# A change to a kernel

A Trainium2 kernel in raw Bass. Each change is traced through the code before it is run; then its result is given, and at the end why.

## The inputs

From the reference program:

~~~python
D_MODEL = 1024
BATCH = 1
SEQ = 512
DEPTH = 1
GROUP_HEADS = 4
HEAD_DIM = 64
GROUP_WIDTH = GROUP_HEADS * HEAD_DIM
N_GROUPS = 4
D_MIX = N_GROUPS * GROUP_WIDTH
IN_SIZES = (GROUP_WIDTH, GROUP_WIDTH, GROUP_WIDTH, GROUP_WIDTH, GROUP_HEADS, GROUP_HEADS, GROUP_WIDTH, GROUP_WIDTH, GROUP_WIDTH, GROUP_WIDTH, GROUP_WIDTH, GROUP_WIDTH, GROUP_WIDTH, GROUP_WIDTH, GROUP_WIDTH, GROUP_WIDTH)
N_IN = sum(IN_SIZES)
MLSTM_F_OFFSET = 4 * GROUP_WIDTH + GROUP_HEADS
MLSTM_CHUNK = 64
HGRN_CHUNK = 64
SCONV_WIDTH = 3
MOBA_BLOCK = 256
MOBA_TOPK = 3
MOBA_QCHUNK = 32
REL_BUCKETS = 32
REL_MAX_DIST = 128
N_MEM = 256
CROSS_HEADS = 4
CROSS_HEAD_DIM = 128
CROSS_WIDTH = CROSS_HEADS * CROSS_HEAD_DIM
D_FF = 2816
FFN_CONV_WIDTH = 3
RMS_EPS = 1e-6
NEG_BIG = -1e30
DEPTH_2 = 2
A_Q_HEADS = 8
A_KV_HEADS = 2
A_GROUP = A_Q_HEADS // A_KV_HEADS
A_WINDOW = 128
A_BLOCK = 128
B_HEADS = 8
GRID_W = 64
NA_KH = 8
NA_KW = 16
RET_HEADS = 8
RET_DK = D_MODEL // RET_HEADS
RET_CHUNK = 128
def setup_inputs(seed=0):
    out = dict(first_inputs(seed))
    for name, value in second_inputs(seed + 1).items():
        if name != "x":
            out[name + "_2"] = value
    return out
def setup_inputs(seed=0):
    import zlib
    import numpy as np
    out = dict(_drawn_inputs(seed))
    spreads = {}
    factors = {'mlstm_norm': 3.037,
     'hgrn_norm': 2.92,
     'ffn_conv_b': 8.0,
     'attn_norm_e_2': 8.0,
     'q_norm_a_2': 8.0,
     'k_norm_a_2': 8.0,
     'sink_a_2': 6.083,
     'q_norm_b_2': 8.0,
     'k_norm_b_2': 8.0,
     'rpb_b_2': 8.0,
     'ret_norm_o_2': 4.645,
     'ret_gn_o_2': 8.0,
     'mlp_norm_2': 3.254}
    for name, (base, spread) in spreads.items():
        noise = np.random.default_rng([zlib.crc32(name.encode()), seed]).standard_normal(out[name].shape)
        drawn = base * np.exp(spread * noise) if base else spread * noise
        out[name] = jnp.asarray(drawn.astype(out[name].dtype))
    for name, factor in factors.items():
        out[name] = (out[name] * factor).astype(out[name].dtype)
    return out
~~~

## The kernel

This version passes the check below. Parts that the changes do not touch are left out, as marked.

~~~python
from contextlib import ExitStack
import numpy as np
import concourse.bass as bass
from concourse import mybir
F32 = mybir.dt.float32
F32R = mybir.dt.float32r
U32 = mybir.dt.uint32
ALU = mybir.AluOpType
ACT = mybir.ActivationFunctionType
AX_X = mybir.AxisListType.X
AX_XY = mybir.AxisListType.XY
P = 128
D = 1024
KT = D // P
N = 512
T = N // P
M = 256
HD = 64
G = 256
FF1 = 2816
NEG = -1.0e30
LEAST = -3.0e38
# ... lines 23 to 29 left out
U_EVEN_IN = 18
# ... lines 31 to 33 left out
KV_EARLY = 6
# ... lines 35 to 55 left out
FIRST = {}
_n = 0
for _name, _count in ORDER:
    FIRST[_name] = _n
    _n += _count
UNITS = _n
RING = 4
FILL_START, FILL_LEVELS, FILL_MLSTM = 3, (0, 1, 2, 3, 4, 5), 5
W_IN_P = 28
FIRST_BLOCKS = (22, 23, 24, 25, 20, 21, 26, 27)
LATER_BLOCKS = tuple(range(0, 20))
assert FILL_START + 2 * len(FILL_LEVELS) + FILL_MLSTM == len(LATER_BLOCKS)
PCOL = {}
# ... lines 69 to 75 left out
    PCOL[_name] = _c
    _c += _w
PARAMS = _c
# ... lines 79 to 123 left out
def build(nc, x_in, mem_in, w_in, par_in, con_in, moba_in, alibi_in, na_in, dist_in, out):
    with ExitStack() as ctx:
        def sb(name, shape, dt=F32):
            return ctx.enter_context(nc.sbuf_tensor(name, shape, dt))
        def sem(name):
            return ctx.enter_context(nc.semaphore(name))
        gemm_ps = ctx.enter_context(nc.psum_tensor("gemm_ps", [P, 2, N], F32))
        score_ps = ctx.enter_context(nc.psum_tensor("score_ps", [P, 2, N], F32))
        turn_ps = ctx.enter_context(nc.psum_tensor("turn_ps", [P, 2, N], F32))
        out_ps = ctx.enter_context(nc.psum_tensor("out_ps", [P, 2, N], F32))
        x = sb("x", [P, KT, N])
        xh = sb("xh", [P, KT, N], F32R)
        xl = sb("xl", [P, KT, N], F32R)
# ... lines 137 to 141 left out
        y_all = sb("y_all", [P, (KT + 1) * N])
        y = y_all[:, :].rearrange("p (b n) -> p b n", n=N)
        y_r = nc.alloc_sbuf_tensor_at("y_r", [P, KT * N], F32R, offset=y_at)
        par = sb("par", [P, PARAMS])
        con = sb("con", [P, CONSTS])
        eps = sb("eps", [P, 4])
        small = sb("small", [P, 64])
        sq = sb("sq", [P, 2, N])
        rstd = sb("rstd", [P, N])
        tmp = sb("tmp", [P, 2, N])
# ... lines 152 to 155 left out
        def region(first, blocks, dt=F32):
# ... lines 157 to 160 left out
        ident = c_("ident", P)
        ones = c_("ones", P)
        def p_(name, i, p0=0, p1=P):
            return par[p0:p1, PCOL[name] + i:PCOL[name] + i + 1]
        proj1 = region(0, W_IN_P)
        M_Q, M_K, M_V, M_O, C_B, C_C, C_H, A_Q, A_K, A_V, H_Q, H_F, H_I, H_G = range(0, W_IN_P, 2)
        edge = region(28, 4)
        conv_padded = arena[:, 24 * N:25 * N + 4]
        values1 = arena[:, 32 * N:34 * N].rearrange("p (t c) -> p t c", c=G)
# ... lines 170 to 173 left out
        moba_bias = region(8, 4)
# ... lines 175 to 179 left out
        E_AQ, E_AK, E_AV, E_BQ, E_BK, E_BV = 0, 4, 5, 6, 10, 14
        proj2 = region(0, U_EVEN_IN)
        values_a = arena[:, 18 * N:19 * N].rearrange("p (t c) -> p t c", c=P)
        values_b = arena[:, 19 * N:23 * N].rearrange("p (t c) -> p t c", c=4 * P)
        alibi = arena[:, 23 * N:29 * N].rearrange("p (h k) -> p h k", h=8)
        na_all = arena[:, 29 * N:43 * N]
        na_bias = [na_all[:, 0:8 * 256].rearrange("p (h k) -> p h k", h=8),
                   na_all[:, 8 * 256:8 * 640].rearrange("p (h k) -> p h k", h=8),
                   na_all[:, 8 * 640:8 * 896].rearrange("p (h k) -> p h k", h=8)]
        na_bias = [na_bias[0], na_bias[1], na_bias[1], na_bias[2]]
# ... lines 190 to 200 left out
        def memory_unit(u):
            return FIRST["memory0"] + u if u < KV_EARLY else FIRST["memory1"] + u - KV_EARLY
        def later_unit(i):
            return FIRST["in"] + 1 + len(FIRST_BLOCKS) + i
# ... lines 205 to 259 stand in the diff
        cross_v = arena[:, 13 * N:15 * N].rearrange("p (t c) -> p t c", c=N)
        mem_raw = arena[:, 20 * N:24 * N].rearrange("p (b m) -> p b m", m=M)
        mem_h = arena_r[:, 36 * N:40 * N].rearrange("p (b m) -> p b m", m=M)
        mem_l = arena_r[:, 0:4 * N].rearrange("p (b m) -> p b m", m=M)
# ... lines 264 to 283 left out
        dve_step = sem("dve_step")
# ... lines 285 to 298 left out
        values_free = sem("values_free")
        scores_ready = sem("scores_ready")
        scores_used = sem("scores_used")
        logits_ready = sem("logits_ready")
        exp_ready = sem("exp_ready")
        probs_ready = sem("probs_ready")
        probs_turned = sem("probs_turned")
        probs_copied = sem("probs_copied")
        keys_ready = sem("keys_ready")
        item_done = sem("item_done")
        high_ready = sem("high_ready")
        group_used = sem("group_used")
# ... lines 311 to 338 left out
            def take(s, by=1):
                taken[s] = taken.get(s, 0) + by
                eng.wait_ge(s, taken[s])
# ... lines 342 to 375 left out
        def _(pe):
            take, taken = counter(pe)
            meetings, blocks_split = [0], [0]
            def meet():
                meetings[0] += 1
                pe.drain().then_inc(at_pe, 1)
                pe.wait_ge(at_act, meetings[0])
                pe.wait_ge(at_dve, meetings[0])
# ... lines 384 to 397 left out
            def unit(n, h, l, nkt=KT, width=N):
                pe.wait_ge(unit_split, n + 1)
                if n >= 2:
                    pe.wait_ge(emptied, n - 1)
                products(n, nkt, h, l, width)
# ... lines 403 to 413 left out
            def units(n0, count, h, l, nkt=KT, width=N, fresh=False, summing=False):
                if fresh:
                    pe.wait_ge(unit_split, n0 + 1)
                    if n0 >= 2:
                        pe.wait_ge(emptied, n0 - 1)
# ... lines 419 to 463 left out
            def turn_values(blocks):
                for i, a in enumerate(blocks):
                    if i >= 2:
                        take(copied_v)
                    for t in range(a.shape[1] // P):
# ... lines 469 to 479 stand in the diff
                    take(probs_ready)
                    for c in range(it["nk"] // P):
                        m = pe.transpose(turn_ps[:, i % 2, c * P:(c + 1) * P], y[:, i % 3, c * P:(c + 1) * P],
                                         ident)
                    m.then_inc(probs_turned, 1)
                def values(i, it):
# ... lines 486 to 492 stand in the diff
                                      stop=(c == chunks - 1))
                    m.then_inc(item_done, 1)
                n = len(items)
                for i in range(n + 3):
                    if i < n:
                        scores(i, items[i])
                    if 2 <= i < n + 2:
# ... lines 500 to 509 stand in the diff
                                 values1[:, j, h * HD:(h + 1) * HD], w[:, j * N + j * P:(j + 1) * N], **flags)
            filled = [0]
            def fill(count=1):
                for _ in range(count):
                    unit(later_unit(filled[0]), xh, xl)
                    filled[0] += 1
            def mlstm():
# ... lines 517 to 525 left out
                for h in range(4):
                    w = weights[h % 2]
                    kb = (M_K if h % 2 else M_V) + h // 2
# ... lines 529 to 534 left out
                    for j in range(T + 2):
                        if j < T:
                            if h > 0 or j >= 2:
                                take(scores_used)
                            pe.matmul(score_ps[:, j % 2, j * P:N], proj1[:, kb, j * P:(j + 1) * P],
                                      proj1[:, M_Q + h // 2, j * P:N], start=True, stop=True).then_inc(scores_ready, 1)
# ... lines 541 to 551 left out
            def hgrn():
# ... lines 553 to 556 left out
                for b in range(2):
# ... lines 558 to 566 left out
                    for lev in range(len(LEVELS) + 1):
                        take(level_ready)
                        for s in range(2):
# ... lines 570 to 575 left out
                            m.then_inc(scores_ready, 1)
# ... lines 577 to 583 left out
            def retention(h, s):
                v0, v1 = (head_in[h % 2][:, b, :] for b in (2, 3))
                def scores(j):
                    for i, (kp, qp) in enumerate(((0, 0), (0, 1), (1, 0))):
                        m = pe.matmul(score_ps[:, j % 2, :], ret_qk[kp][:, 1, j * P:(j + 1) * P], ret_qk[qp][:, 0, :],
                                      start=(i == 0), stop=(i == 2))
                    m.then_inc(scores_ready, 1)
                def values(j):
                    take(weights_ready)
                    for c in range(2):
                        for i, (vp, wp) in enumerate(((0, 0), (0, 1), (1, 0))):
                            m = pe.matmul(out_ps[:, c, :], values_hl[vp][:, j, c * P:(c + 1) * P], ret_w[wp][:, j, :],
                                          start=(j == 0 and i == 0), stop=(j == T - 1 and i == 2))
                    if j == T - 1:
                        m.then_inc(weights_used, 1)
# ... lines 599 to 621 left out
                elif s == 4:
                    take(square_added)
                    pe.matmul(turn_ps[:, 0, :], ones, sq[:, 0, :], start=True, stop=True).then_inc(square_used, 1)
# ... lines 625 to 631 left out
            meet()
            for kt in range(KT):
                column_sum(kt, M, 1)
# ... lines 635 to 645 stand in the diff
            for u in range(KV_EARLY, 8):
                unit(memory_unit(u), mem_h, mem_l, width=M)
# ... lines 648 to 654 stand in the diff
                pe.wait_ge(emptied, n - 1)
                for i, o in enumerate((score_ps[:, n % 2, :], gemm_ps[:, n % 2, :])):
                    for kt in range(4):
# ... lines 658 to 660 left out
                        last = pe.matmul(o, wl[:, n % RING, w], xh[:, kt, :], start=False, stop=(kt == 3))
                last.then_inc(unit_done, 1)
# ... lines 663 to 668 left out
            units_summed(FIRST["fdown2"], *hidden[0], nkt=FF1_PARTS[2], fresh=True)
            units(FIRST["even_in"], 6, xh, xl, fresh=True, summing=True)
# ... lines 671 to 692 stand in the diff
            units(out + 2, KT - 2, xh, xl)
            added_sum()
# ... lines 695 to 730 left out
        def _(act):
            take, taken = counter(act)
            meetings, steps = [0], [0]
            def meet():
                meetings[0] += 1
                act.drain().then_inc(at_act, 1)
                act.wait_ge(at_pe, meetings[0])
                act.wait_ge(at_dve, meetings[0])
# ... lines 739 to 743 left out
            def raise_to(n):
                while raised[0] <= min(n, UNITS - 1):
                    k = raised[0]
                    act.wait_ge(unit_in[k % RING], 16 * (k // RING + 1))
                    if k >= RING:
                        act.wait_ge(unit_done, k + 1 - RING)
                    act.activation(wh[:, k % RING, :], raw[:, k % RING, :], ACT.Copy).then_inc(high_split, 1)
                    raised[0] += 1
            def squares(src, nb, width=N):
                for b in range(nb):
                    if b >= 2:
                        take(square_used)
                    act.activation(sq[:, b % 2, 0:width], src[b], ACT.Square).then_inc(square_ready, 1)
# ... lines 757 to 765 left out
            def high_and_square(src, gain, h, b, ready=None, width=N, base=None):
                if ready is not None:
                    ready(b)
                if h is not None:
                    act.activation(h[:, b, 0:width], src[:, b, 0:width], ACT.Copy,
                                   scale=p_(gain, b)).then_inc(high_made, 1)
# ... lines 772 to 776 left out
                act.activation(sq[:, b % 2, 0:width], src[:, b, 0:width],
                               ACT.Square).then_inc(square_ready if base is None else square_made, 1)
            def finish_norm(dst, width=N, bank=0):
                take(square_used, 2)
                act.activation(dst, turn_ps[:, bank, 0:width], ACT.Sqrt, bias=eps[:, 0:1],
                               scale=1.0 / D).then_inc(std_ready, 1)
            def stored(n0):
                def ready(b):
                    act.wait_ge(emptied, n0 + b + 1)
# ... lines 786 to 793 left out
            def head_norm(src):
                squares(src, len(src))
                act.activation(roots, turn_ps[:, 0, :], ACT.Sqrt, bias=eps[:, 0:1],
                               scale=1.0 / HD).then_inc(std_ready, 1)
            def copy_values(dst):
                for i, o in enumerate(dst):
                    take(turned_v)
# ... lines 801 to 820 stand in the diff
                    if whole:
                        act.activation(y[:, 5 + it["group"], :], out_ps[:, it["group"] % 2, :],
                                       ACT.Identity).then_inc(high_ready, 1)
                        return
                    o, a = xh[:, it["to"], :], out_ps[:, it["group"] % 2, :]
                    if it["turned"]:
                        o = o.rearrange("p (r c) -> p c r", r=8)
                        a = a.rearrange("p (c r) -> p c r", r=8)
# ... lines 829 to 846 stand in the diff
                act.wait_ge(emptied, n + 1)
                act.activation(proj1[:, b, :], proj1[:, b, :], ACT.Identity,
                               bias=p_("b_in", b)).then_inc(bias_added, 1)
# ... lines 850 to 854 left out
            def mlstm():
# ... lines 856 to 858 left out
                act.activation(gate_b[f, :], gate_a[f, :], ACT.Ln, bias=1.0).then_inc(gate_fun, 1)
                copy_values([values1[:, :, b * P:(b + 1) * P] for b in range(2)])
                act.drain().then_inc(values_free, 1)
                fill()
                take(cols_turned)
                act.activation(small[:, 32:48], turn_ps[:, 0, 0:16], ACT.Identity).then_inc(cols_ready, 1)
# ... lines 865 to 874 left out
                act.activation(gate_g[0:4, :], turn_ps[0:4, 1, :], ACT.Abs).then_inc(gate_fun, 1)
                for b in range(2):
                    step(act.activation(proj1[:, M_O + b, :], proj1[:, M_O + b, :], ACT.Sigmoid))
            def hgrn():
                first = [(FIRST["in"] + 1 + i, b) for i, b in enumerate(FIRST_BLOCKS)]
# ... lines 880 to 882 left out
                act.activation(small[:, 18:20], small[:, 16:18], ACT.Exp).then_inc(gate_fun, 1)
# ... lines 884 to 893 left out
                act.wait_ge(bias_added, len(first))
# ... lines 895 to 899 left out
                act.drain().then_inc(values_free, 1)
# ... lines 901 to 939 left out
            def retention(h, s):
# ... lines 941 to 951 left out
                elif s == 3:
# ... lines 953 to 956 left out
                    for c in range(2):
                        act.activation(sq[:, c, :], out_ps[:, c, :], ACT.Square).then_inc(square_made, 1)
                elif s == 4:
                    take(square_used)
                    take(square_added)
                    act.activation(rstd_r[:, :], turn_ps[:, 0, :], ACT.Sqrt, bias=eps[:, 1:2],
                                   scale=1.0 / G).then_inc(ret_std, 1)
                    if h + 1 < RH:
                        make_decay()
            def mlp(name, p):
                for b in range(FF2_PARTS[p]):
# ... lines 968 to 970 left out
                    act.activation(hidden[p % 2][0][:, b, :], sq[:, b % 2, :], ACT.Copy).then_inc(hidden_raw, 1)
# ... lines 972 to 975 left out
            def gated():
                b = 0
                for p in range(len(FF1_PARTS)):
                    for i in range(FF1_PARTS[p]):
                        take(conv_ready)
                        act.activation(sq[:, b % 2, :], tmp[:, b % 2, :], ACT.Silu,
                                       bias=p_("ffn_conv_b", b)).then_inc(hidden_raw, 1)
# ... lines 983 to 1004 left out
            finish_norm(mem_rstd, M, 1)
            head_norm([m[:, b, :] for m in (mixed, mixed_m) for b in range(2)])
            take(conv_done)
# ... lines 1008 to 1022 stand in the diff
                raise_to(FIRST["co"] + b // 2 + 3)
            prepare(y, None, None, crossed, added=True)
            prepare(x, "norm_ffn_pre", xh, lambda b: take(block_ready))
            gated()
            act.wait_ge(emptied, FIRST["fdown1"] + KT)
            act.dma_start(arena[:, 23 * N:29 * N], alibi_in).then_inc(layer_tables_in, 16)
            act.dma_start(na_all, na_in).then_inc(layer_tables_in, 16)
            prepare(y, None, None, stored(FIRST["fdown2"]), added=True)
# ... lines 1031 to 1045 stand in the diff
            for p in (1, 2, 3):
                mlp("m", p)
                raise_past(f"mdown{p - 1}")
# ... lines 1049 to 1053 left out
            act.activation(small[:, 32:48], small[:, 16:32], ACT.Ln, bias=1.0).then_inc(gate_fun, 1)
# ... lines 1055 to 1083 left out
        def _(dve):
            take, taken = counter(dve)
            meetings = [0]
            def meet():
                meetings[0] += 1
                dve.drain().then_inc(at_dve, 1)
                dve.wait_ge(at_pe, meetings[0])
                dve.wait_ge(at_act, meetings[0])
            def done(ins, s=dve_step):
                ins.then_inc(s, 1)
                take(s)
            def stt(o, a, scalar, b, op0, op1, s=dve_step):
                done(dve.scalar_tensor_tensor(out=o, in0=a, scalar=scalar, in1=b, op0=op0, op1=op1), s)
# ... lines 1097 to 1153 left out
            def store_one(n0, b, first):
                dve.wait_ge(unit_done, n0 + b + 1)
                ps = gemm_ps[:, (n0 + b) % 2, :]
# ... lines 1157 to 1160 left out
            def add(n0, gain=None, h=None, l=None):
                for b in range(KT):
                    dve.wait_ge(unit_done, n0 + b + 1)
                    done(dve.tensor_tensor(x[:, b, :], x[:, b, :], gemm_ps[:, (n0 + b) % 2, :], ALU.add), emptied)
                    if gain:
                        low(x, gain, h, l, b)
                        add_square(b)
# ... lines 1168 to 1197 stand in the diff
                        done(dve.memset(eps[:, 2:3], 0.0), group_used)
                        return
                    h, l, a = xh[:, it["to"], :], xl[:, it["to"], :], out_ps[:, it["group"] % 2, :]
                    if it["turned"]:
                        h, l = (v.rearrange("p (r c) -> p c r", r=8) for v in (h, l))
                        a = a.rearrange("p (c r) -> p c r", r=8)
                    done(dve.tensor_tensor(l, a, h.bitcast(F32), ALU.subtract), group_used)
                n = len(items)
                for i in range(n + 4):
                    if i < n:
                        logits(i, items[i])
                    if 1 <= i <= n:
                        divide(i - 1, items[i - 1])
                    if i >= 4 and items[i - 4]["last"]:
                        outputs(items[i - 4])
                    between(i)
                take(probs_turned, 3)
# ... lines 1215 to 1328 left out
                    def scores(lev):
                        mask = con[:, CCOL["level"] + lev * P:CCOL["level"] + (lev + 1) * P].bitcast(U32)
                        for s in range(2):
                            take(scores_ready)
                            done(dve.copy_predicated(
                                diagonal(s), mask.unsqueeze(1).broadcast_to([P, T, P]),
                                score_ps[:, s, :].rearrange("p (j c) -> p j c", c=P)), scores_used)
# ... lines 1336 to 1453 left out
            for b in range(KT):
                low(mem_raw, "mem_norm", mem_h, mem_l, b, dve_step, M)
            inverse(mem_rstd)
# ... lines 1457 to 1478 stand in the diff
            for b in range(KT):
                if b < 8 - KV_EARLY:
                    memory_scaled(KV_EARLY + b)
                add_normed("norm_mix_post", "norm_cross_pre", b)
            low(x, "norm_cross_pre", xh, xl, KT - 1)
            inverse()
# ... lines 1485 to 1491 stand in the diff
                dve.wait_ge(unit_done, n + 1)
                done(dve.tensor_copy(y[:, 2 * i, :], score_ps[:, n % 2, :]))
# ... lines 1494 to 1507 left out
            for b in range(6):
                scaled(FIRST["even_in"] + b, proj2[:, b, :])
# ... lines 1510 to 1533 stand in the diff
            mlp("m", 0)
            for p in (1, 2, 3):
# ... lines 1536 to 1604 left out
        heads = []
# ... lines 1606 to 1615 left out
    par = np.zeros((P, PARAMS), np.float32)
# ... lines 1617 to 1633 left out
    sink = inp["sink_a_2"][0][[0, 4, 1, 5, 2, 6, 3, 7]]
# ... lines 1635 to 1650 left out
    for t, lo, hi in ((0, 0, 2), (1, 0, 3), (3, 2, 4)):
# ... lines 1652 to 1683 left out
~~~

## The check

Each version is built for the chip and then run in the instruction-level simulator with its race detector on. The run must end, and the outputs must be finite and agree with the reference within bounds. A version can fail by a data race, a semaphore race, a deadlock, NaN or inf, wrong values, a read of memory that it has not written, or a refusal by the build. The simulator fills memory that was never written with NaN and refuses most reads of bytes that still belong to an earlier tile.

## Change 1, to the kernel above

~~~diff
--- before.py
+++ after.py
@@ -205,55 +205,38 @@
         def ret_unit(h):
             half = 0 if h in ODD_HEADS[0] else 1
             return FIRST[f"odd_in{half}"] + U_HEAD * (h - ODD_HEADS[half][0])
-        def attention_items(kind):
+        def cross_items():
+            return [dict(q=cross_q[:, b, t * P:(t + 1) * P], k=cross_k[:, b, :], nk=M,
+                         v=[cross_v[:, c, b * P:(b + 1) * P] for c in range(2)],
+                         tile=t, group=b, last=t == T - 1, first=t == 0, to=b)
+                    for b in range(4) for t in range(T)]
+        def pair_items(kind):
             items = []
-            if kind == "moba":
-                for b in range(2):
-                    for t in range(T):
-                        for s in range(2):
-                            nk = (t + 1) * P
-                            r = slice(s * HD, (s + 1) * HD)
-                            items.append(dict(
-                                q=proj1[:, A_Q + b, t * P:(t + 1) * P], k=proj1[:, (A_V if s == 0 else A_K) + b, 0:nk], nk=nk,
-                                bias=moba_bias[:, 2 * b + s, (3 - t) * P:4 * P], sink=None,
-                                v=[values1[:, c, (2 * b + s) * HD:(2 * b + s + 1) * HD] for c in range(t + 1)],
-                                rows=r, tile=t, group=b, last=t == T - 1 and s == 1, first=t == 0 and s == 0,
-                                to=4 + b, turned=False))
-            elif kind == "cross":
-                for b in range(4):
-                    for t in range(T):
-                        items.append(dict(
-                            q=cross_q[:, b, t * P:(t + 1) * P], k=cross_k[:, b, :], nk=M, bias=None,
-                            sink=None, v=[cross_v[:, c, b * P:(b + 1) * P] for c in range(2)],
-                            rows=slice(0, P), tile=t, group=b, last=t == T - 1, first=t == 0, to=b, turned=False))
-            elif kind == "window":
-                for b in range(4):
-                    for t in range(T):
-                        lo, hi = max(t - 1, 0), min(t + 2, T)
-                        for s in range(2):
-                            r = slice(s * HD, (s + 1) * HD)
-                            items.append(dict(
-                                q=proj2[:, E_AQ + b, t * P:(t + 1) * P], k=proj2[:, E_AV if s == 0 else E_AK, lo * P:hi * P],
-                                nk=(hi - lo) * P, bias=alibi[:, 2 * b + s, (lo - t + 1) * P:(hi - t + 1) * P],
-                                sink=p_("sink", 2 * b + s),
-                                v=[values_a[:, c, s * HD:(s + 1) * HD] for c in range(lo, hi)],
-                                rows=r, tile=t, group=b, last=t == T - 1 and s == 1, first=t == 0 and s == 0,
-                                to=b, turned=False))
-            else:
-                for b in range(4):
-                    for t in range(T):
-                        lo, hi = max(t - 1, 0), min(t + 2, T)
-                        for s in range(2):
-                            r = slice(s * HD, (s + 1) * HD)
-                            items.append(dict(
-                                q=proj2[:, E_BQ + b, t * P:(t + 1) * P],
-                                k=proj2[:, (E_BV if s == 0 else E_BK) + b, lo * P:hi * P],
-                                nk=(hi - lo) * P, bias=na_bias[t][:, 2 * b + s, :],
-                                sink=None,
-                                v=[values_b[:, c, (2 * b + s) * HD:(2 * b + s + 1) * HD] for c in range(lo, hi)],
-                                rows=r, tile=t, group=b, last=t == T - 1 and s == 1, first=t == 0 and s == 0,
-                                to=4 + b, turned=True))
+            for b in range(2 if kind == "moba" else 4):
+                for t in range(T):
+                    lo, hi = (0, t + 1) if kind == "moba" else (max(t - 1, 0), min(t + 2, T))
+                    qs, ks = slice(t * P, (t + 1) * P), slice(lo * P, hi * P)
+                    it = dict(nk=(hi - lo) * P, tile=t, group=b, last=t == T - 1, first=t == 0, turned=False, sink=None)
+                    heads = [slice((2 * b + s) * HD, (2 * b + s + 1) * HD) for s in range(2)]
+                    if kind == "moba":
+                        it.update(q=proj1[:, A_Q + b, qs], k=proj1[:, A_K + b, ks], to=4 + b,
+                                  bias=[moba_bias[:, 2 * b + s, (3 - t) * P:4 * P] for s in range(2)],
+                                  v=[[values1[:, c, r] for c in range(lo, hi)] for r in heads])
+                    elif kind == "window":
+                        it.update(q=proj2[:, E_AQ + b, qs], k=proj2[:, E_AK, ks], to=b,
+                                  bias=[alibi[:, 2 * b + s, (lo - t + 1) * P:(hi - t + 1) * P] for s in range(2)],
+                                  sink=par[:, PCOL["sink"] + 2 * b:PCOL["sink"] + 2 * b + 2],
+                                  v=[[values_a[:, c, s * HD:(s + 1) * HD] for c in range(lo, hi)] for s in range(2)])
+                    else:
+                        it.update(q=proj2[:, E_BQ + b, qs], k=proj2[:, E_BK + b, ks], to=4 + b, turned=True,
+                                  bias=[na_bias[t][:, 2 * b + s, :] for s in range(2)],
+                                  v=[[values_b[:, c, r] for c in range(lo, hi)] for r in heads])
+                    items.append(it)
             return items
+        def pair_probs(i, s, nk, wide):
+            a = (2 * (i % 3) + s) * (N if wide else 3 * P)
+            return y_all[:, a:a + nk]
+        pair_turned = (tmp, sq)
         cross_q = region(4, 4)
         cross_k = arena[:, 28 * N:30 * N].rearrange("p (b m) -> p b m", m=M)
         cross_vf = arena[:, 30 * N:32 * N].rearrange("p (b m) -> p b m", m=M)
@@ -469,11 +452,11 @@
                         m = pe.transpose(turn_ps[:, i % 2, t * P:(t + 1) * P], a[:, t * P:(t + 1) * P], ident)
                     m.then_inc(turned_v, 1)
                 take(copied_v, min(2, len(blocks)))
-            def attention(items, between=lambda i: None):
+            def attention(items):
                 groups0 = taken.get(group_used, 0)
                 def scores(i, it):
                     if i >= 2:
-                        take(exp_ready if it["bias"] is None else scores_used)
+                        take(exp_ready)
                     pe.matmul(score_ps[:, i % 2, 0:it["nk"]], it["q"], it["k"], start=True,
                               stop=True).then_inc(scores_ready, 1)
                 def turned(i, it):
@@ -486,7 +469,7 @@
                     take(probs_copied)
                     if it["first"] and it["group"] >= 2:
                         pe.wait_ge(group_used, groups0 + it["group"] - 1)
-                    o = out_ps[it["rows"], it["group"] % 2, it["tile"] * P:(it["tile"] + 1) * P]
+                    o = out_ps[:, it["group"] % 2, it["tile"] * P:(it["tile"] + 1) * P]
                     chunks = it["nk"] // P
                     for c in range(chunks):
                         m = pe.matmul(o, it["v"][c], y[:, 3 + i % 2, c * P:(c + 1) * P], start=(c == 0),
@@ -500,10 +483,48 @@
                         turned(i - 2, items[i - 2])
                     if i >= 3:
                         values(i - 3, items[i - 3])
+                take(exp_ready, 2)
+                taken[group_used] = groups0 + items[-1]["group"] + 1
+            def pair_attention(items, between=lambda i: None, wide=False):
+                groups0 = taken.get(group_used, 0)
+                def scores(i, it):
+                    if i:
+                        take(scores_used)
+                    for s in range(2):
+                        r = slice(s * HD, (s + 1) * HD)
+                        m = pe.matmul(score_ps[:, s, 0:it["nk"]], it["q"][r, :], it["k"][r, :], start=True, stop=True)
+                    m.then_inc(scores_ready, 1)
+                def turned(i, it):
+                    take(probs_ready)
+                    for s in range(2):
+                        a = pair_probs(i, s, it["nk"], wide)
+                        for c in range(it["nk"] // P):
+                            t = slice(c * P, (c + 1) * P)
+                            m = pe.transpose(turn_ps[:, s, t], a[:, t], ident)
+                    m.then_inc(probs_turned, 1)
+                def values(i, it):
+                    if it["first"] and it["group"] >= 2:
+                        pe.wait_ge(group_used, groups0 + it["group"] - 1)
+                    chunks = it["nk"] // P
+                    for c in range(chunks):
+                        for s in range(2):
+                            o = out_ps[s * HD:(s + 1) * HD, it["group"] % 2, it["tile"] * P:(it["tile"] + 1) * P]
+                            m = pe.matmul(o, it["v"][s][c], pair_turned[i % 2][:, s, c * P:(c + 1) * P],
+                                          start=(c == 0), stop=(c == chunks - 1))
+                    m.then_inc(item_done, 1)
+                n = len(items)
+                for i in range(n + 3):
+                    if i < n:
+                        scores(i, items[i])
+                    if i >= 3:
+                        take(probs_copied)
+                    if 2 <= i < n + 2:
+                        turned(i - 2, items[i - 2])
+                    if i >= 3:
+                        values(i - 3, items[i - 3])
                     between(i)
-                take(exp_ready if items[0]["bias"] is None else scores_used, 2)
-                if items[0]["bias"] is not None:
-                    taken[exp_ready] = taken.get(exp_ready, 0) + n
+                take(scores_used)
+                taken[exp_ready] = taken.get(exp_ready, 0) + n
                 taken[group_used] = groups0 + items[-1]["group"] + 1
             def weighted(h, w, j, **flags):
                 return pe.matmul(out_ps[(h % 2) * HD:(h % 2 + 1) * HD, h // 2, j * P:N],
@@ -635,11 +656,11 @@
             head_norm(4)
             meet()
             turn_values([proj1[:, A_V, :], proj1[:, A_V + 1, :]])
-            take(keys_ready, 2)
+            take(keys_ready)
             def early_memory(i):
-                if i % 3 == 1 and i // 3 < KV_EARLY:
-                    unit(memory_unit(i // 3), mem_h, mem_l, width=M)
-            attention(attention_items("moba"), early_memory)
+                if i % 2 == 1 and i // 2 < KV_EARLY:
+                    unit(memory_unit(i // 2), mem_h, mem_l, width=M)
+            pair_attention(pair_items("moba"), early_memory, wide=True)
             meet()
             units(FIRST["mix"], KT, xh, xl)
             added_sum()
@@ -648,7 +669,7 @@
             units(FIRST["cross_q"], 4, xh, xl, fresh=True, summing=True)
             meet()
             turn_values([cross_vf[:, b, :] for b in range(4)])
-            attention(attention_items("cross"))
+            attention(cross_items())
             meet()
             for n in range(FIRST["co"], FIRST["co"] + U_CO):
                 pe.wait_ge(unit_split, n + 1)
@@ -671,22 +692,20 @@
             pe.wait_ge(emptied, FIRST["even_in"] + 6)
             turn_values([proj2[:, E_AV, :]])
             head_norm(5)
-            take(keys_ready)
             def neighbour_unit(i):
-                if i % 3 == 1 and i // 3 < 12:
-                    unit(FIRST["even_in"] + 6 + i // 3, xh, xl)
-            attention(attention_items("window"), neighbour_unit)
+                if 1 <= i <= 12:
+                    unit(FIRST["even_in"] + 5 + i, xh, xl)
+            pair_attention(pair_items("window"), neighbour_unit)
             meet()
             turn_values([proj2[:, E_BV + b, :] for b in range(4)])
             head_norm(8)
-            take(keys_ready, 4)
             meet()
             out = FIRST["even_out"]
             def window_part(i):
-                if i in (8, 14, 20, 26):
-                    k = (i - 8) // 6
+                if i in (4, 7, 10, 13):
+                    k = (i - 4) // 3
                     begun(out + k // 2, 2 * (k % 2), 2 * (k % 2) + 2, xh, xl, fresh=False)
-            attention(attention_items("neighbour"), window_part)
+            pair_attention(pair_items("neighbour"), window_part)
             meet()
             for n in (out, out + 1):
                 products(n, KT, xh, xl, N, start=4)
@@ -801,20 +820,50 @@
                     w = o.shape[1] * P
                     act.activation(o, turn_ps[:, i % 2, 0:w].rearrange("p (t c) -> p t c", c=P),
                                    ACT.Identity).then_inc(copied_v, 1)
-            def attention(items, whole=False, between=lambda i: None):
+            def attention(items):
                 items0 = taken.get(item_done, 0)
                 def exps(i, it):
                     take(logits_ready)
                     s, a = 8 * (i % 3), y[:, i % 3, 0:it["nk"]]
-                    if it["sink"] is not None:
-                        act.activation(small[:, s + 2:s + 3], it["sink"], ACT.Exp, bias=small[:, s:s + 1], scale=-1.0)
-                    act.activation(a, score_ps[:, i % 2, 0:it["nk"]] if it["bias"] is None else a, ACT.Exp,
+                    act.activation(a, score_ps[:, i % 2, 0:it["nk"]], ACT.Exp,
                                    bias=small[:, s:s + 1], accum_out=small[:, s + 1:s + 2]).then_inc(exp_ready, 1)
                 def copies(i, it):
                     take(probs_turned)
                     if i >= 2:
                         act.wait_ge(item_done, items0 + i - 1)
                     act.activation(y[:, 3 + i % 2, 0:it["nk"]], turn_ps[:, i % 2, 0:it["nk"]],
+                                   ACT.Identity).then_inc(probs_copied, 1)
+                def outputs(i, it):
+                    act.wait_ge(item_done, items0 + i + 1)
+                    act.activation(xh[:, it["to"], :], out_ps[:, it["group"] % 2, :],
+                                   ACT.Identity).then_inc(high_ready, 1)
+                n = len(items)
+                for i in range(n + 4):
+                    if i < n:
+                        exps(i, items[i])
+                    if 2 <= i < n + 2:
+                        copies(i - 2, items[i - 2])
+                    if i >= 4 and items[i - 4]["last"]:
+                        outputs(i - 4, items[i - 4])
+                taken[item_done] = items0 + n
+            def pair_attention(items, whole=False, between=lambda i: None, wide=False):
+                items0 = taken.get(item_done, 0)
+                def exps(i, it):
+                    take(logits_ready)
+                    a = 12 * (i % 3)
+                    for s in range(2):
+                        if it["sink"] is not None:
+                            act.activation(small[:, a + 4 + s:a + 5 + s], it["sink"][:, s:s + 1], ACT.Exp,
+                                           bias=small[:, a + s:a + s + 1], scale=-1.0)
+                        p = pair_probs(i, s, it["nk"], wide)
+                        m = act.activation(p, p, ACT.Exp, bias=small[:, a + s:a + s + 1],
+                                           accum_out=small[:, a + 2 + s:a + 3 + s])
+                    m.then_inc(exp_ready, 1)
+                def copies(i, it):
+                    take(probs_turned)
+                    if i >= 2:
+                        act.wait_ge(item_done, items0 + i - 1)
+                    act.activation(pair_turned[i % 2][:, :, 0:it["nk"]], turn_ps[:, :, 0:it["nk"]],
                                    ACT.Identity).then_inc(probs_copied, 1)
                 def outputs(i, it):
                     act.wait_ge(item_done, items0 + i + 1)
@@ -829,18 +878,18 @@
                     act.activation(o, a, ACT.Identity).then_inc(high_ready, 1)
                 n = len(items)
                 for i in range(n + 4):
+                    if 2 <= i < n + 2:
+                        copies(i - 2, items[i - 2])
                     if i < n:
                         exps(i, items[i])
-                    if 2 <= i < n + 2:
-                        copies(i - 2, items[i - 2])
                     if i >= 4 and items[i - 4]["last"]:
                         outputs(i - 4, items[i - 4])
                     between(i)
                 taken[item_done] = items0 + n
-            def beside(n0, count):
+            def beside(n0, count, every):
                 def between(i):
-                    if i % 3 == 2 and i // 3 < count:
-                        raise_to(n0 + i // 3 + 3)
+                    if i >= 1 and (i - 1) % every == 0 and (i - 1) // every < count:
+                        raise_to(n0 + (i - 1) // every + 3)
                 return between
             filled = [0]
             def add_bias(n, b):
@@ -1008,15 +1057,14 @@
             act.dma_start(arena[:, 8 * N:12 * N], moba_in).then_inc(moba_table_in, 16)
             meet()
             copy_values([values1[:, :, b * P:(b + 1) * P] for b in range(2)])
-            act.drain().then_inc(values_free, 1)
-            attention(attention_items("moba"), between=beside(FIRST["memory0"], KV_EARLY))
+            pair_attention(pair_items("moba"), between=beside(FIRST["memory0"], KV_EARLY, 2), wide=True)
             meet()
             prepare(y, None, None, stored(FIRST["mix"]), added=True)
             prepare(x, "norm_cross_pre", xh, added_to(FIRST["memory1"] + 3, 2))
             raise_to(FIRST["co"] + 2)
             meet()
             copy_values([cross_v[:, :, b * P:(b + 1) * P] for b in range(4)])
-            attention(attention_items("cross"))
+            attention(cross_items())
             meet()
             def crossed(b):
                 act.wait_ge(emptied, FIRST["co"] + b // 2 + 1)
@@ -1031,15 +1079,14 @@
             prepare(x, "attn_norm_e_2", xh, lambda b: take(block_ready))
             raise_to(FIRST["even_in"] + 8)
             copy_values([values_a])
-            act.drain().then_inc(values_free, 1)
             take(proj_raw)
             head_norm([proj2[:, E_AQ + b, :] for b in range(5)])
-            attention(attention_items("window"), whole=True, between=beside(FIRST["even_in"] + 6, 12))
+            pair_attention(pair_items("window"), whole=True, between=beside(FIRST["even_in"] + 6, 12, 1))
             meet()
             copy_values([values_b[:, :, b * P:(b + 1) * P] for b in range(4)])
             head_norm([proj2[:, E_BQ + b, :] for b in range(8)])
             meet()
-            attention(attention_items("neighbour"))
+            pair_attention(pair_items("neighbour"))
             meet()
             prepare(x, "mlp0", mh, stored(FIRST["even_out"]), added=True)
             mlp("m", 0)
@@ -1168,30 +1215,59 @@
             def part_heads(k, other):
                 done(dve.tensor_scalar(other, k, c_("half", 2)[:, 0:1], None, ALU.mult))
                 done(dve.tensor_scalar(k, k, c_("half", 2)[:, 1:2], None, ALU.mult), keys_ready)
-            def attention(items, between=lambda i: None, whole=False):
+            def attention(items):
                 def logits(i, it):
                     take(scores_ready)
                     s = 8 * (i % 3)
-                    ps, top = score_ps[:, i % 2, 0:it["nk"]], small[:, s:s + 1]
                     if i >= 3:
                         take(probs_turned)
-                    if it["bias"] is None:
-                        done(dve.tensor_reduce(top, ps, AX_X, ALU.max, negate=True), logits_ready)
-                        return
-                    done(dve.tensor_tensor_reduce(y[:, i % 3, 0:it["nk"]], ps, it["bias"], 1.0, LEAST, ALU.add,
-                                                  ALU.max, small[:, s + 4:s + 5]), scores_used)
-                    if it["sink"] is None:
-                        done(dve.tensor_scalar(top, small[:, s + 4:s + 5], -1.0, None, ALU.mult), logits_ready)
-                    else:
-                        stt(top, small[:, s + 4:s + 5], -1.0, it["sink"], ALU.mult, ALU.min, logits_ready)
+                    done(dve.tensor_reduce(small[:, s:s + 1], score_ps[:, i % 2, 0:it["nk"]], AX_X, ALU.max,
+                                           negate=True), logits_ready)
                 def divide(i, it):
                     take(exp_ready)
                     s = 8 * (i % 3)
                     total, a = small[:, s + 1:s + 2], y[:, i % 3, 0:it["nk"]]
-                    if it["sink"] is not None:
-                        done(dve.tensor_tensor(total, total, small[:, s + 2:s + 3], ALU.add))
                     done(dve.reciprocal(small[:, s + 3:s + 4], total))
                     done(dve.tensor_scalar(a, a, small[:, s + 3:s + 4], None, ALU.mult), probs_ready)
+                def outputs(it):
+                    take(high_ready)
+                    done(dve.tensor_tensor(xl[:, it["to"], :], out_ps[:, it["group"] % 2, :],
+                                           xh[:, it["to"], :].bitcast(F32), ALU.subtract), group_used)
+                n = len(items)
+                for i in range(n + 4):
+                    if i < n:
+                        logits(i, items[i])
+                    if 1 <= i <= n:
+                        divide(i - 1, items[i - 1])
+                    if i >= 4 and items[i - 4]["last"]:
+                        outputs(items[i - 4])
+                take(probs_turned, 3)
+            def pair_attention(items, between=lambda i: None, whole=False, wide=False):
+                def logits(i, it):
+                    take(scores_ready)
+                    if i >= 3:
+                        take(probs_turned)
+                    a = 12 * (i % 3)
+                    top, most = small[:, a:a + 2], small[:, a + 6:a + 8]
+                    for s in range(2):
+                        done(dve.tensor_tensor_reduce(pair_probs(i, s, it["nk"], wide), score_ps[:, s, 0:it["nk"]],
+                                                      it["bias"][s], 1.0, LEAST, ALU.add, ALU.max,
+                                                      small[:, a + 6 + s:a + 7 + s]), scores_used if s else dve_step)
+                    if it["sink"] is None:
+                        done(dve.tensor_scalar(top, most, -1.0, None, ALU.mult), logits_ready)
+                    else:
+                        stt(top, most, -1.0, it["sink"], ALU.mult, ALU.min, logits_ready)
+                def divide(i, it):
+                    take(exp_ready)
+                    a = 12 * (i % 3)
+                    total, part = small[:, a + 2:a + 4], small[:, a + 8:a + 10]
+                    if it["sink"] is not None:
+                        done(dve.tensor_tensor(total, total, small[:, a + 4:a + 6], ALU.add))
+                    done(dve.reciprocal(part, total))
+                    for s in range(2):
+                        p = pair_probs(i, s, it["nk"], wide)
+                        done(dve.tensor_scalar(p, p, small[:, a + 8 + s:a + 9 + s], None, ALU.mult),
+                             probs_ready if s else dve_step)
                 def outputs(it):
                     take(high_ready)
                     if whole:
@@ -1457,22 +1533,21 @@
             mixers_out()
             meet()
             dve.wait_ge(moba_table_in, 16)
-            take(values_free)
-            for b in range(2):
-                part_heads(proj1[:, A_K + b, :], proj1[:, A_V + b, :])
+            keys = proj1[:, A_K:A_K + 2, :]
+            done(dve.tensor_scalar(keys, keys, HD ** -0.5, None, ALU.mult), keys_ready)
             def memory_scaled(u):
                 o = cross_k if u < 4 else cross_vf
                 scaled(memory_unit(u), o[:, u % 4, :], width=M, rs=mem_rstd)
             def split_mixer(i):
-                if i % 3 == 2 and i // 3 < 6:
-                    b = i // 3
+                if i % 2 == 0 and 1 <= i // 2 <= 6:
+                    b = i // 2 - 1
                     to, src = ((0, M_O), (1, M_O + 1), (2, C_H), (3, C_H + 1), (6, H_G), (7, H_G + 1))[b]
                     split(proj1[:, src, :], xh[:, to, :], xl[:, to, :])
             def beside(i):
                 split_mixer(i)
-                if i % 3 == 1 and i // 3 < KV_EARLY:
-                    memory_scaled(i // 3)
-            attention(attention_items("moba"), beside)
+                if i % 2 == 1 and i // 2 < KV_EARLY:
+                    memory_scaled(i // 2)
+            pair_attention(pair_items("moba"), beside, wide=True)
             meet()
             store(FIRST["mix"], True, squared=True)
             inverse()
@@ -1485,7 +1560,7 @@
             for b in range(4):
                 scaled(FIRST["cross_q"] + b, cross_q[:, b, :], factor=P ** -0.5)
             meet()
-            attention(attention_items("cross"))
+            attention(cross_items())
             meet()
             for i in range(U_CO):
                 n = FIRST["co"] + i
@@ -1510,24 +1585,22 @@
             done(dve.memset(eps[:, 2:3], 0.0), proj_raw)
             sinks = par[:, PCOL["sink"]:PCOL["sink"] + 8]
             done(dve.tensor_scalar(sinks, sinks, -1.0, None, ALU.mult))
+            for name in ("ka", "kb"):
+                done(dve.tensor_scalar(p_(name, 0), p_(name, 0), HD ** -0.5, None, ALU.mult))
             head_norm([proj2[:, E_AQ + b, :] for b in range(5)], [p_("qa", 0)] * 4 + [p_("ka", 0)])
-            take(values_free)
-            part_heads(proj2[:, E_AK, :], proj2[:, E_AV, :])
             dve.wait_ge(layer_tables_in, 32)
             def neighbour_unit(i):
-                if i % 3 == 1 and i // 3 < 12:
-                    b = 6 + i // 3
+                if 1 <= i <= 12:
+                    b = 5 + i
                     scaled(FIRST["even_in"] + b, proj2[:, b, :].rearrange("p (c r) -> p r c", r=8),
                            src=lambda a: a.rearrange("p (r c) -> p r c", r=8))
-            attention(attention_items("window"), neighbour_unit, whole=True)
+            pair_attention(pair_items("window"), neighbour_unit, whole=True)
             meet()
             for b in range(4):
                 split(y[:, 5 + b, :], xh[:, b, :], xl[:, b, :])
             head_norm([proj2[:, E_BQ + b, :] for b in range(8)], [p_("qb", 0)] * 4 + [p_("kb", 0)] * 4)
-            for b in range(4):
-                part_heads(proj2[:, E_BK + b, :], proj2[:, E_BV + b, :])
-            meet()
-            attention(attention_items("neighbour"))
+            meet()
+            pair_attention(pair_items("neighbour"))
             meet()
             add(FIRST["even_out"], "mlp0", mh, ml)
             inverse()
~~~

### Trace

1. The diff in order:
 - Item builders: `cross_items()` (16 items) and `pair_items(kind)`, one item per (group, tile) holding both heads. `pair_probs` places probabilities in `y_all`; `pair_turned = (tmp, sq)`.
 - PE: `attention` is now cross only. `pair_attention` uses `score_ps` banks 0/1 and `turn_ps` banks 0/1 by head, plus `out_ps` halves.
 - PE calls: `keys_ready` takes cut from 2, 1 and 4 to 1, 0 and 0. `early_memory`, `neighbour_unit` and `window_part` are re-indexed.
 - ACT: `pair_attention`, copies placed before exps, `beside(n0, count, every)`, two `values_free` increments removed.
 - DVE: `pair_attention`, `small` stride 12, `part_heads` calls replaced by scaling, two `values_free` takes removed, `split_mixer`, `beside` and `neighbour_unit` re-indexed.

2. Item counts. `for b in range(2 if kind == "moba" else 4)` with `for t in range(T)` and T = 4 gives 8 moba items and 16 for window and neighbour. The old moba list also looped over `s`, so it had 16. Moba has therefore halved.

3. Do the probability buffers fit? `y_all` has 9*512 = 4608 columns. Wide: 5*512 + 512 = 3072. Narrow: 5*384 + 384 = 2304, while window outputs start at `y[:, 5]` = 2560. Both layouts stay clear. `small` reaches 24 + 9 = 33 of 64 columns. What the left-out lines keep in columns 22 to 33 is not visible.

4. Score banks. `scores` issues two matmuls with rows 0-63 and 64-127 into different banks, so the row-tile collision within one bank does not arise. At i = 1 PE takes `scores_used`, which DVE raises after the s = 1 reduction; the s = 0 reduction was already waited by `done`. Takes: 7 in the loop plus 1 at the end, against 8 increments for moba. This balances.

5. Turn banks are no longer alternated by item. Can `turned(1)` overwrite what `copies(0)` still reads? At i = 3, `take(probs_copied)` comes before `turned(i - 2)`, so copy 0 is complete. Over i = 3..n+2 there are n takes for n copies. That closes it.

6. Output groups. s = 0 and s = 1 are open together in one bank, on partitions 0-63 and 64-127. The Trainium skill's PSUM page states that a first matmul clears the written bits per bank and per 32-partition quadrant, so groups in different quadrants are independent. The values are safe. `copies(i)` reuses `pair_turned[i % 2]` only once `item_done` reaches `items0 + i - 1`, that is, item i-2 is done.

7. Moba keys: one `tensor_scalar` on `proj1[:, A_K:A_K + 2, :]`, blocks 16 and 17, in place in SBUF. It raises `keys_ready` once, and PE takes it once. Matched. Both removed `values_free` increments pair with removed DVE takes.

8. PE side work in moba, n = 8. The loop is `for i in range(n + 3)`, so i = 0..10. `early_memory` fires on `i % 2 == 1 and i // 2 < KV_EARLY`, with KV_EARLY = 6.
 - i = 1: `memory_unit(0)`; i = 3: 1; i = 5: 2; i = 7: 3; i = 9: 4.
 - `memory_unit(5)` would need i = 11, and the last i is 10.
 So PE issues five early units. Later it issues only `range(KV_EARLY, 8)`, which is units 6 and 7. Unit 5 is never issued. In the earlier version n = 16 gave i up to 18, and i = 16 issued unit 5.

9. Does DVE also stop at five? Its loop is `for i in range(n + 4)`, so i = 0..11. `beside(11)` satisfies 11 % 2 == 1 and 5 < 6, so `memory_scaled(5)` runs, calling `scaled(memory_unit(5), ...)`. The body of `scaled` is left out. Its visible siblings, `store_one` and `add`, wait `unit_done >= n0 + b + 1` before reading `gemm_ps`.

10. Semaphore values. Let m0 = FIRST["memory0"]. After PE's i = 9, `unit_done` = m0 + 5. A wait in the siblings' form for unit 5 needs m0 + 6. PE finishes i = 10, passes the final `take(scores_used)`, enters `meet()`, drains, and waits `at_dve`. DVE cannot raise `at_dve` while in `beside(11)`. PE cannot raise `unit_done` while in `meet()`. That is a closed cycle.

11. Does ACT break it? At i = 11, `beside` calls `raise_to(m0 + 8)`; k = m0 + 8 needs `unit_done >= m0 + 5`, already met. ACT then enters its own `meet()` and waits for DVE. It issues no matmul.

12. Could the hang vanish if `scaled` had no such wait? PE would next run the mix units. `unit_done` would stay one short of their absolute numbers: after the eighth mix unit it is FIRST["mix"] + 7, while `store_one` for b = 7 waits FIRST["mix"] + 8. The next units are 6 and 7 of the memory, so a later unit would release that wait, and the shortfall would carry on to the final absolute wait on `unit_done`. So the missing unit leaves an unmet count in either case.

13. Mixer splits in the same DVE loop: `i % 2 == 0 and 1 <= i // 2 <= 6` needs i = 2, 4, ..., 12. The last i is 11, so b = 5 (`H_G + 1` into `xh[:, 7]`, `xl[:, 7]`) is skipped. Mix would then read stale operands. This is a second fault, of wrong values, met after the stall.

14. Window side work: n = 16, PE i = 0..18, and `1 <= i <= 12` issues all twelve units. ACT at step i raises even_in + 6 + i + 2, and `raise_to(even_in + 8)` covers the first three. `window_part` uses i = 4, 7, 10, 13; at i = 4, `values(1)` is just issued, and the steps stay inside the loop. What `begun` reads is `xh`/`xl` blocks 0-3, split before the `meet()`.

15. Window keys: PE no longer takes `keys_ready` before `scores(0)`, and no `meet()` stands between. Whether PE's `head_norm(5)` waits for DVE's last multiplication lies in left-out lines, so this stays open. It comes long after moba.

16. Ranking. The lost `memory_unit(5)` follows from fixed Python loop bounds and holds on every schedule. It stops DVE inside moba attention with PE and ACT at the meeting. The lost split of step 13 and the open ordering of step 15 lie behind it. No printed operand suggests a build refusal of an instruction. The forecast is a deadlock at the end of the moba attention: DVE waiting for a sixth memory unit that PE never issues.

Verdict before the run: it deadlocks (chance of passing: 3 in 100).

### Result

The version deadlocked.

~~~text
DeadlockException: Deadlock detected!
simulate(): machine quiescent with 8 timeline(s) still parked — deadlock:
  Core 0: PE waits for DVE, DVE waits for PE.
  The program has branches, so an instruction said to be still to come may never run.
  Core 0: PE is stuck at I-1602 (RegisterMove, just after kernel.py:512): at_dve (Sem130) is 4 and must be >= 5. DVE I-13165 (Drain, just before kernel.py:1205) would add 1, but comes 2 instructions after I-13162, where DVE is stuck; 6 more instructions would add to it.
  Core 0: DVE is stuck at I-13162 (TensorScalarPtr, kernel.py:1143): unit_done (Sem120) is 34 and must be >= 35. PE I-1637 (Matmult, kernel.py:375) would add 1, but comes 27 instructions after I-1602, where PE is stuck; 247 more instructions would add to it.
  Core 0: ACT is stuck at I-10188 (Activation, kernel.py:779): at_dve (Sem130) is 4 and must be >= 5. DVE I-13165 (Drain, just before kernel.py:1205) would add 1, but comes 2 instructions after I-13162, where DVE is stuck; 6 more instructions would add to it.
  Core 0: PL is stuck at I-157 (TensorTensor, kernel.py:349): high_split (Sem118) is 38 and must be >= 39. ACT I-10192 (Activation, kernel.py:769) would add 1, but comes 2 instructions after I-10188, where ACT is stuck; 300 more instructions would add to it.
  Core 0: SP is stuck at I-16316 (FusedRegOps, just before kernel.py:341): unit_done (Sem120) is 34 and must be >= 35. PE I-1637 (Matmult, kernel.py:375) would add 1, but comes 27 instructions after 
~~~

## Trying a fix

Steps 8 to 10: DVE, stuck at unit_done 34, needs 35, step 10's m0 + 6 for memory unit 5. PE and ACT await DVE's at_dve 5. Cure: `early_memory` takes even steps 0 to 10; the same slip in step 13's `split_mixer` is shifted likewise.

~~~diff
--- before.py
+++ after.py
@@ -659,5 +659,5 @@
             take(keys_ready)
             def early_memory(i):
-                if i % 2 == 1 and i // 2 < KV_EARLY:
+                if i % 2 == 0 and i // 2 < KV_EARLY:
                     unit(memory_unit(i // 2), mem_h, mem_l, width=M)
             pair_attention(pair_items("moba"), early_memory, wide=True)
@@ -1540,6 +1540,6 @@
                 scaled(memory_unit(u), o[:, u % 4, :], width=M, rs=mem_rstd)
             def split_mixer(i):
-                if i % 2 == 0 and 1 <= i // 2 <= 6:
-                    b = i // 2 - 1
+                if i % 2 == 0 and i // 2 < 6:
+                    b = i // 2
                     to, src = ((0, M_O), (1, M_O + 1), (2, C_H), (3, C_H + 1), (6, H_G), (7, H_G + 1))[b]
                     split(proj1[:, src, :], xh[:, to, :], xl[:, to, :])
~~~

PE issues unit k at i = 2k, DVE empties it at 2k + 1, so all six meet. Unit 0 at i = 0 needs its weights raised before the attention; the earlier version, whose first `beside` raise came after `exps(2)`, already needed that. All six splits fit. The main risk is step 15: window scores without `keys_ready` may race with DVE's head normalisation, whose end on PE is left out. Chance of passing: 68 in 100.

The patched version passed the check.

The run confirms the deadlock is gone and no race was reported, so step 15's window order stood in it; the patched version was not run on a chip. The patch cures the fault: six units and six splits fit their loops. It gives up no overlap or part of the change. The `split_mixer` hunk was not tested alone. PE could instead issue the leftover unit after its loop, before `meet()`; that was not run, and the sixth split would still need a cure of its own, such as the `split_mixer` hunk.

## Why change 1 failed

The rule that decides the case comes from the code's own loop bounds: every unit that one engine awaits before a meeting must be issued by another engine before the issuing engine waits there. Sixteen moba items left slack on both engines: PE reached its sixth unit at i = 16 and DVE its sixth split at i = 17, before either loop ended.

A chip would hang too, because the waits are unsatisfiable in the program itself. The Trainium skill's page on debugging hangs names unsatisfiable semaphore waits as a usual cause.

The trace in hindsight. The trace's verdict was right; steps 8 to 10 decided it and hold. `high_split` at 38 fits step 11's `raise_to(m0 + 8)` with m0 = 29.

Step 9 inferred the wait in `scaled` from its siblings, since the body is left out; the message confirms a DVE wait on `unit_done`. Step 12's alternative, without that wait, was not run. Its claim that memory units 6 and 7 would release the wait of `store_one` passes over `added_sum()`, which PE calls between the mix units and those two units; its body is left out, so PE might stall there first, and that claim is unsupported. The deadlock forecast does not rest on it.

Step 13's lost sixth split is real in the code but was not reached. The patched version issues it at i = 10. Step 15 rests on left-out lines; the patched version kept its window lines and passed with the race detector on, which speaks against a race there without showing which wait gives the order.

To carry over. When a change shortens a loop that carries side work for several engines, or re-indexes that work, list the side units each engine reaches at its own last index (here `n + 3` on PE, `n + 4` on DVE, as exclusive bounds) and compare both with the required count before the next meeting.
